# A change to a kernel

A Trainium2 kernel in Tile. Each change is traced through the code before it is run; then its result is given, and at the end why.

## The inputs

From the reference program:

~~~python
D_MODEL = 1024
BATCH = 1
SEQ = 512
DEPTH = 1
CHUNK = 64
Q_BLOCK = 128
HEAD_DIM = 64
N_HEADS_SB = 8
N_HEADS_FOX = 8
D_SB = N_HEADS_SB * HEAD_DIM
D_FOX = N_HEADS_FOX * HEAD_DIM
N_BRANCH = 2
IN_SIZES = (D_SB, D_SB, D_SB, D_SB,
            D_FOX, D_FOX, D_FOX, D_FOX,
            N_HEADS_FOX,
            N_BRANCH * D_MODEL)
D_IN = sum(IN_SIZES)
EPS = 1e-6
NEG_BIG = -1e30
N_MEM = 256
MIX_WIDTH = D_MODEL
DA_WIDTH = MIX_WIDTH // 2
CV_WIDTH = MIX_WIDTH - DA_WIDTH
DA_HEADS = 4
DA_VDIM = DA_WIDTH // DA_HEADS
DA_QKDIM = DA_VDIM // 2
ROT_DIM = DA_QKDIM // 4
ROPE_THETA = 500000.0
CV_KERNEL = 31
X_HEADS = 4
X_HEAD_DIM = D_MODEL // X_HEADS
D_FF = 2816
FFN_KERNEL = 3
Q_COLS = DA_HEADS * 2 * DA_QKDIM
K_COLS = DA_HEADS * 2 * DA_QKDIM
V_COLS = DA_HEADS * DA_VDIM
CV_COLS = 2 * CV_WIDTH
IN_COLS = Q_COLS + K_COLS + V_COLS + CV_COLS
_drawn_inputs = setup_inputs
def setup_inputs(seed=0):
    out = dict(first_inputs(seed))
    for name, value in second_inputs(seed + 1).items():
        if name != "x":
            out[name + "_2"] = value
    return out
def setup_inputs(seed=0):
    import zlib
    import numpy as np
    out = dict(_drawn_inputs(seed))
    spreads = {}
    factors = {'norm_g': 5.564,
     'b_gate': 8.0,
     'norm_mix_g_2': 3.1,
     'lam_q1_2': 8.0,
     'lam_k1_2': 2.839,
     'subln_g_2': 5.929,
     'cv_dw_b_2': 3.525,
     'cv_ln_g_2': 6.006,
     'cv_ln_b_2': 6.723,
     'norm_cross_g_2': 8.0,
     'norm_mem_g_2': 8.0,
     'norm_ffn_g_2': 3.988,
     'norm_final_g_2': 2.855}
    for name, (base, spread) in spreads.items():
        noise = np.random.default_rng([zlib.crc32(name.encode()), seed]).standard_normal(out[name].shape)
        drawn = base * np.exp(spread * noise) if base else spread * noise
        out[name] = __import__('jax').numpy.asarray(drawn.astype(out[name].dtype))
    for name, factor in factors.items():
        out[name] = (out[name] * factor).astype(out[name].dtype)
    return out
~~~

## The kernel

This version passes the check below. Parts that the changes do not touch are left out, as marked.

~~~python
from contextlib import ExitStack
import concourse.bass as bass
import concourse.tile as tile
from concourse import mybir
from concourse._compat import with_exitstack
F32 = mybir.dt.float32
F32R = mybir.dt.float32r
BF16 = mybir.dt.bfloat16
I32 = mybir.dt.int32
AF = mybir.ActivationFunctionType
ALU = mybir.AluOpType
AX = mybir.AxisListType
PSUM = bass.MemoryType.PSUM
DRAM = bass.MemoryType.DRAM
P = 128
T = 512
NT = 4
D = 1024
KD = 8
NM = 256
NF = 22
EPS = 1e-6
NEG = -1e30
LAM_INIT = 0.2
PI = 3.1415925
C2PI = (6.28125, 0.0019350051879882812, 3.019813448190689e-07)
CV_UNITS = (1, 1, 1, 1)
UNITS = {}
N_UNITS = 0
def _add(name, n):
    global N_UNITS
    UNITS[name] = N_UNITS
    N_UNITS += n
for _name, _n in (
    ("shift", 8), ("scale", 8), ("mgate", 8), ("va", 4), ("za", 4), ("zb", 4), ("qa", 4), ("ka", 4),
    ("wf", 1), ("vb", 4), ("qb", 4), ("kb", 4), ("g", 16), ("osb", 4), ("ofox", 4), ("wout", 8),
    ("u2", 8), ("cd", sum(CV_UNITS)), ("v2", 4), ("q2", 4), ("k2", 4), ("mk", 8), ("mv", 8), ("wo2c", 4), ("wo2a", 4), ("cq", 8), ("co", 8),
    ("up", 44), ("down", 24),
):
    _add(_name, _n)
VEC = {}
N_VEC = 0
def _vadd(name, n):
    global N_VEC
    VEC[name] = (N_VEC, n)
    N_VEC += n
# ... lines 47 to 52 left out
    _vadd(_name, _n)
CST = {"ident": (0, 128), "freq": (128, 8), "msb": (136, 128), "mfox": (264, 128), "sel": (392, 1024)}
N_CST = 1416
START_LO = "DDPPPPPPPP"
N_FRONT = 10
AR_BUFS = 8
SQ_AT = (0, 0, 1, 1, 2, 2, 3, 3)
ADA_LOADS = (2, 2, 2, 2, 2, 2)
ADA_AT = (1, 1, 2, 2, 3, 3, 4, 4, 5, 5, 6, 6, 7, 7, 8, 8)
NORM_AT = 4
H_AT = (6, 6, 7, 7, 8, 8, 9, 9)
SPINS = (0, 2, 2, 2, 2, 3, 3, 3, 3, 3)
B1_LO = "DP"
B2_LO = 24 * "P" + 5 * "DP"
SPIN = (6, 8)
DENSE_LO = "DP"
FFN_LO = "DP"
CONV_POOL = (8, 8, 8, 8)
QK_BUFS = 6
N_ZB = 3
TR_TAG = "pv"
HT_TAG = "z"
CP_BUFS = 5
END_POOL = ((), (2, 5))
END_PAIRS = (0, 2, 4, 6)
CQ_PS = "zlzlllll"
BLOCKS = ("q2:0 q2:1 k2:0 k2:1 u2:0 u2:4 v2:0 v2:1 u2:1 u2:5 cd:0 u2:2 u2:6 cd:1 q2:2 q2:3 k2:2 k2:3 cd:2 u2:3 u2:7 "
          "v2:2 v2:3 cd:3 mv:2 mv:3 mv:4 mv:5 mv:6 mv:7 wo2a:0 wo2a:1 wo2a:2 wo2a:3")
AFTER = {4: "q0", 5: "k0", 6: "s0", 7: "t0 q1", 8: "x0 k1", 9: "v0 s1", 10: "n0 t1", 11: "o0 x1", 12: "v1", 13: "n1",
         14: "o1", 18: "q2", 19: "k2", 20: "s2", 21: "t2 q3", 22: "x2 k3", 23: "v2 s3", 24: "n2 t3", 25: "o2 x3",
         26: "v3", 27: "n3", 28: "o3", 29: "l0 l1", 30: "l2", 31: "l3", 32: "l4"}
BACK_AT = 23
FILL_V, FILL_P = 4, 3
@with_exitstack
def block_kernel(ctx, tc, wts, vec, c_row, lam_v, cst, x_t, mem_t, pos, out):
    nc = tc.nc
    pe, act, dve, pool = nc.tensor, nc.scalar, nc.vector, nc.gpsimd
    def f32(ap):
        return ap.bitcast(F32)
    const = ctx.enter_context(tc.tile_pool(name="const", bufs=1))
    wrp = ctx.enter_context(tc.tile_pool(name="wr", bufs=3))
    whp = ctx.enter_context(tc.tile_pool(name="wh", bufs=3))
    wlp = ctx.enter_context(tc.tile_pool(name="wl", bufs=3))
    hp = ctx.enter_context(tc.tile_pool(name="h", bufs=24))
    smp = ctx.enter_context(tc.tile_pool(name="small", bufs=2))
    dramp = ctx.enter_context(tc.tile_pool(name="dram", bufs=1, space=DRAM))
    ps = ctx.enter_context(tc.tile_pool(name="ps", bufs=1, space=PSUM))
    def ps_lin(n=T):
        return ps.tile([P, n], F32, tag="lin", bufs=3, name="lin")
    def ps_z():
        return psz.tile([P, T], F32, tag="z", bufs=3, name="z")
    def ps_pv():
        return psz.tile([P, T], F32, tag="pv", bufs=1, name="pv")
    def ps_sm():
        return ps.tile([P, T], F32, tag="sm", bufs=1, name="sm")
    def htile(dt=F32R):
        return hp.tile([P, T], dt, tag="h", name="h")
    def mm(o, lhsT, rhs, start, stop):
        pe.matmul(o, lhsT=lhsT, rhs=rhs, start=start, stop=stop, skip_group_check=True)
    def load(i, n=D):
        raw = wrp.tile([P, D], F32, tag="wr", name="wr")
        nc.sync.dma_start(out=raw[:, :n], in_=wts[i, :, :n])
        return raw
    lo_on = {"D": dve, "P": pool}
    lo_seq = ["D", 0]
    def lo_engine():
        lo_seq[1] += 1
        return lo_on[lo_seq[0][lo_seq[1] % len(lo_seq[0])]]
    def split(raw, n=D):
        hi = whp.tile([P, D], F32R, tag="wh", name="wh")
        lo = wlp.tile([P, D], F32R, tag="wl", name="wl")
        act.copy(out=hi[:, :n], in_=raw[:, :n])
        lo_engine().tensor_tensor(out=lo[:, :n], in0=raw[:, :n], in1=f32(hi[:, :n]), op=ALU.subtract)
        return hi, lo
    def unit(name, j, n=D):
        return split(load(UNITS[name] + j, n), n)
    def mm3(o, wh, wl, xh, xl, start, stop):
        mm(o, wh, xh, start, False)
        mm(o, wh, xl, False, False)
        mm(o, wl, xh, False, stop)
    def lin_k(o, w, off, xs, start=True, stop=True):
        wh, wl = w
        n = len(xs)
        for j, (xh, xl) in enumerate(xs):
            c = slice(off + j * P, off + (j + 1) * P)
            mm3(o, wh[:, c], wl[:, c], xh, xl, start and j == 0, stop and j == n - 1)
    def chunk(name, c, xs, ps_=None):
        o = (ps_ or ps_lin)()
        lin_k(o, unit(name, c), 0, xs)
        return o
    def tok(name, xs, parts=(0,), ps_=None):
        banks = {p: [o(), o()] for p, o in zip(parts, ps_ or [ps_lin] * len(parts))}
        for kk in range(2):
            for p in parts:
                wh, wl = unit(name, 2 * p + kk)
                tok_unit(banks[p], wh, wl, kk, xs)
        return [banks[p] for p in parts]
# ... lines 150 to 162 left out
    def split_sb(src, hi=None, lo=None):
        hi = htile() if hi is None else hi
        lo = htile() if lo is None else lo
        act.copy(out=hi, in_=src)
        dve.tensor_tensor(out=lo, in0=src, in1=f32(hi), op=ALU.subtract)
        return hi, lo
    def scaled_split(src, g):
        hi, lo = htile(), htile()
        act.activation(out=hi, in_=src, func=AF.Identity, scale=g)
        dve.scalar_tensor_tensor(out=lo, in0=src, scalar=g, in1=f32(hi), op0=ALU.mult, op1=ALU.subtract)
        return hi, lo
    vecs = const.tile([P, N_VEC], F32, name="vecs")
    idf = const.tile([P, P + 8], F32, name="idf")
    start = ExitStack()
    st = start.enter_context(tc.tile_pool(name="start", bufs=1))
    xt0 = st.tile([P, KD, T], F32, name="xt0")
    def V(name, j=0, n=1):
        o = VEC[name][0] + j
        return vecs[:, o:o + n]
    def C(name):
        o, n = CST[name]
        return csts[:, o:o + n]
    ones = const.tile([P, P], F32, name="ones")
    warm = const.tile([P, 1], F32, name="warm")
    ident = idf[:, :P]
    freq = idf[:, P:]
    identb = const.tile([P, P], BF16, name="identb")
    identr = const.tile([P, P], F32R, name="identr")
    msb = const.tile([P, P], BF16, name="msb")
    mfox = const.tile([P, P], BF16, name="mfox")
    def col_sums(accs, ps_=None):
        o = (ps_ or ps_sm)()
        for a, acc in enumerate(accs):
            for i in range(NT):
                pe.matmul(o[:, a * NT + i:a * NT + i + 1], lhsT=acc[:, i * P:(i + 1) * P],
                          rhs=ones[:, 0:1], start=True, stop=True)
        return o[:, :len(accs) * NT]
    def rsq_v(o, v, eng=dve):
        w = o.shape[1]
        t = smp.tile([P, 16], F32, tag="rq", name="rq")[:, :w]
        act.activation(out=t, in_=v, func=AF.Sqrt)
        dve.reciprocal(out=o, in_=t)
        eng.tensor_tensor(out=t, in0=o, in1=o, op=ALU.mult)
        eng.tensor_tensor(out=t, in0=t, in1=v, op=ALU.mult)
        eng.tensor_scalar(out=t, in0=t, scalar1=-0.5, scalar2=1.5, op0=ALU.mult, op1=ALU.add)
        eng.tensor_tensor(out=o, in0=o, in1=t, op=ALU.mult)
    def rsq_bits(o, v, bank):
        w = o.shape[1]
        y = bank[:, 32:32 + w]
        t, g = (smp.tile([P, 16], F32, tag="rq" + n, name="rq")[:, :w] for n in "tg")
        dve.tensor_scalar(out=y.bitcast(I32), in0=v.bitcast(I32), scalar1=1, scalar2=None,
                          op0=ALU.arith_shift_right)
        dve.tensor_scalar(out=y.bitcast(I32), in0=y.bitcast(I32), scalar1=-1, scalar2=0x5F3759DF,
                          op0=ALU.mult, op1=ALU.add)
        dve.tensor_scalar(out=g, in0=v, scalar1=-0.5, scalar2=None, op0=ALU.mult)
        for n in range(3):
            dve.tensor_tensor(out=t, in0=y, in1=g, op=ALU.mult)
            dve.tensor_tensor(out=t, in0=t, in1=y, op=ALU.mult)
            dve.scalar_tensor_tensor(out=o if n == 2 else y, in0=t, scalar=1.5, in1=y, op0=ALU.add, op1=ALU.mult)
    def rsq(o, src, n, eng=dve):
        v = smp.tile([P, 16], F32, tag="rv", name="rv")[:, :o.shape[1]]
        dve.tensor_scalar(out=v, in0=src, scalar1=1.0 / n, scalar2=EPS, op0=ALU.mult, op1=ALU.add)
        rsq_v(o, v, eng)
    def bcast_split(col, nt=NT, eng=dve):
        ch = smp.tile([P, NT], F32R, tag="bch", name="bch")
        cl = smp.tile([P, NT], F32R, tag="bcl", name="bcl")
        act.copy(out=ch[:, :nt], in_=col)
        eng.tensor_tensor(out=cl[:, :nt], in0=col, in1=f32(ch[:, :nt]), op=ALU.subtract)
        return ch, cl
    def bcast_mm(col, b, nt=NT, eng=dve):
        ch, cl = col if isinstance(col, tuple) else bcast_split(col, nt, eng)
        for i in range(nt):
            o = b[:, i * P:(i + 1) * P]
            mm(o, ch[:, i:i + 1].to_broadcast([P, P]), identr, i == 0, False)
            mm(o, cl[:, i:i + 1].to_broadcast([P, P]), identr, False, i == nt - 1)
    def bcast(col, o, nt=NT, eng=dve, ps_=None):
        b = (ps_ or ps_sm)()
        bcast_mm(col, b, nt, eng)
        act.copy(out=o, in_=b[:, :nt * P])
    def add_squares(acc, src, first, scale=1.0):
        if first:
            act.activation(out=acc, in_=src, func=AF.Square, scale=scale)
        else:
            q = smp.tile([P, T], F32, tag="sq", name="sq")
            act.activation(out=q, in_=src, func=AF.Square, scale=scale)
            pool.tensor_tensor(out=acc, in0=acc, in1=q, op=ALU.add)
    kv_d = dramp.tile([4, P, D], F32, name="kv_d")
    ms_d = dramp.tile([8, P, T], F32, name="ms_d")
    ma_d = dramp.tile([KD, P, T], F32, name="ma_d")
    mrc = const.tile([P, 2], F32, name="mrc")
    mrb = const.tile([P, NM], F32, name="mrb")
    shift = const.tile([P, KD], F32, name="shift")
    gain = const.tile([P, KD], F32, name="gain")
    mgate = const.tile([P, KD], F32, name="mgate")
    stp = start.enter_context(tc.tile_pool(name="stp", bufs=1, space=PSUM))
    cb = stp.tile([P, D], F32, name="cb")
    xrb = stp.tile([P, T], F32, name="xrb")
    idle = stp.tile([P, T], F32, tag="idle", bufs=1, name="idle")
    zeros = st.tile([P, T], BF16, name="zeros")
    spun = [idle]
    def spin(n):
        for _ in range(n):
            pe.matmul(spun[0], lhsT=zeros[:, :P], rhs=zeros, start=True, stop=True, skip_group_check=True)
    crow = st.tile([1, D], F32, name="crow")
    ms, mt, raws = [], [], []
    def memory(j):
        raw = st.tile([P, D], F32, tag="mr", bufs=2, name="mr")
        nc.sync.dma_start(out=raw.rearrange("p (k m) -> p k m", k=4),
                          in_=mem_t.rearrange("(k p) m -> p k m", p=P)[:, 4 * j:4 * j + 4])
        raws.append(raw)
        for a in range(2):
            hi, lo = htile(), htile()
            src = raw[:, a * T:(a + 1) * T]
            for e in range(2):
# ... lines 277 to 282 left out
                ms.append((hi[:, m], lo[:, m]))
            mt.extend((hi, lo))
    def memory_squares():
        for raw in raws:
            act.activation(out=raw, in_=raw, func=AF.Square)
        s = raws[0]
        dve.tensor_tensor(out=s, in0=s, in1=raws[1], op=ALU.add)
        dve.tensor_tensor(out=s[:, :T], in0=s[:, :T], in1=s[:, T:], op=ALU.add)
        dve.tensor_tensor(out=mrb, in0=s[:, :NM], in1=s[:, NM:T], op=ALU.add)
    raw_of, split_of = {}, {}
    def mem_load(n):
        if n < N_FRONT:
            raw_of[n] = load(UNITS["mk"] + n)
    def mem_split(n):
        if n < N_FRONT:
            lo_seq[:] = START_LO[n], -1
            split_of[n] = split(raw_of.pop(n))
            mem_load(n + 3)
# ... lines 301 to 317 left out
        def out_():
            if kk:
                act.copy(out=q, in_=o)
                for i in range(2):
                    nc.gpsimd.dma_start(out=kv_d[2 + i, :, h * 256:(h + 1) * 256], in_=q[:, i * 256:(i + 1) * 256])
        return out_
    def mem_unit(n):
        q = st.tile([P, T], F32, tag="kvo", bufs=3, name="kvo") if n < 8 or n % 2 else None
        w = split_of.pop(n)
        if n >= 8:
            return memory_values(n - 8, w, ms, q)
        o = ps_lin()[:, :NM]
        lin_k(o, w, 0, ms)
        return lambda: (act.copy(out=q[:, :NM], in_=o),
                        nc.gpsimd.dma_start(out=kv_d[n // 4, :, (n % 4) * NM:(n % 4 + 1) * NM], in_=q[:, :NM]))
    mod = st.tile([P, 2 * KD], F32, name="mod")
    xacc = st.tile([P, T], F32, name="xacc")
    gain0 = st.tile([P, KD], F32, name="gain0")
    xrc = st.tile([P, NT], F32, name="xrc")
    ada_raw = []
    def ada_load():
        i = len(ada_raw)
        r = st.tile([P, D], F32, tag="ar", bufs=AR_BUFS, name="ar")
        nc.sync.dma_start(out=r, in_=wts[UNITS[("shift", "scale")[i % 2]] + i // 2])
        ada_raw.append(r)
    def ada(i):
        r, j, m = ada_raw[i], i // 2, mod[:, i:i + 1]
        dve.scalar_tensor_tensor(out=r, in0=r, scalar=1.0, in1=cb, op0=ALU.mult, op1=ALU.mult, accum_out=m)
        if i % 2 == 0:
            act.activation(out=shift[:, j:j + 1], in_=m, func=AF.Identity, bias=V("b_shift", j))
        else:
            act.activation(out=gain[:, j:j + 1], in_=m, func=AF.Identity, scale=V("norm_g", j),
                           bias=gain0[:, j:j + 1])
    def load_x(k):
        nc.sync.dma_start(out=xt0[:, k:k + 2], in_=x_t[k * P:(k + 2) * P].rearrange("(k p) t -> p k t", p=P))
    def squares_x(i):
        if i == 0:
            act.activation(out=xacc, in_=xt0[:, 0], func=AF.Square)
            return
        q = st.tile([P, T], F32, tag="xq", bufs=3, name="xq")
        act.activation(out=q, in_=xt0[:, i], func=AF.Square)
        dve.tensor_tensor(out=xacc, in0=xacc, in1=q, op=ALU.add)
    def token_h(j):
        sh = shift[:, j:j + 1]
        y = stp.tile([P, T], F32, tag="idle", bufs=1, name="y")
        dve.scalar_tensor_tensor(out=y, in0=xt0[:, j], scalar=gain[:, j:j + 1], in1=xrb, op0=ALU.mult, op1=ALU.mult)
        hi, lo = htile(), htile()
        act.activation(out=hi, in_=y, func=AF.Identity, bias=sh)
        hs.append((hi, lo))
        return lambda: dve.scalar_tensor_tensor(out=lo, in0=y, scalar=sh, in1=f32(hi), op0=ALU.add, op1=ALU.subtract)
    hs = []
    E_ = mybir.EngineType
    with tc.manual_schedule(engines={E_.PE, E_.Activation, E_.DVE, E_.Pool, E_.SP}):
        nc.sync.dma_start(out=vecs, in_=vec)
        nc.sync.dma_start(out=idf, in_=cst[:, :P + 8])
        nc.sync.dma_start(out=crow, in_=c_row)
        dve.memset(ones, 1.0)
        dve.memset(zeros, 0.0)
# ... lines 376 to 390 left out
        for _ in range(4):
            ada_load()
        mem_split(0)
        mem_split(1)
        spun[0] = ps_sm()
        rest = []
        for n in range(N_FRONT):
            if n < len(ADA_LOADS):
                for _ in range(ADA_LOADS[n]):
                    ada_load()
            mem_split(n + 2)
            for k in range(KD):
                if SQ_AT[k] == n:
                    squares_x(k)
            out_ = mem_unit(n)
            spin(SPINS[n])
            if n == NORM_AT:
                for i in range(NT):
# ... lines 409 to 423 left out
                    rest.append(token_h(j))
        rest.pop()()
        memory_squares()
    for i, t in enumerate(mt):
        nc.sync.dma_start(out=ms_d[i], in_=f32(t))
    csts = st.tile([P, D], F32, tag="ar", bufs=AR_BUFS, name="csts")
    nc.sync.dma_start(out=csts[:, :CST["sel"][0]], in_=cst[:, :CST["sel"][0]])
    dve.tensor_copy(out=identb, in_=ident)
    dve.tensor_copy(out=msb, in_=C("msb"))
    dve.tensor_copy(out=mfox, in_=C("mfox"))
    start.close()
    psz = ctx.enter_context(tc.tile_pool(name="psz", bufs=1, space=PSUM))
    ROWS = (((0, 0),), ((1, 0), (3, 384)), ((2, 0),))
    BW = (512, 512, 256)
    COLS = (((3, 0),), ((2, 0), (0, 384)), ((1, 0),))
    E, O = slice(0, 64), slice(64, 128)
    class Lows:
        def __init__(self, ap, n=2):
            self.t, self.n = [], 0
            for j in range(n):
                le, lo = (ap.tile([P, T], F32R, name=f"kl{j}{x}") for x in "eo")
                pool.memset(f32(le[O]), 0.0)
                pool.memset(f32(lo[E]), 0.0)
                self.t.append((le, lo))
        def next(self):
            self.n += 1
            return self.t[self.n % len(self.t)]
    def qk_tiles(ap, lows, n=8):
        return [ap.tile([P, T], F32R, tag="qk", bufs=n, name="qk") for _ in range(4)] + [lows.next()]
    def q_stack(o, scale, qe, qo):
        act.activation(out=qe[E], in_=o[E], func=AF.Copy, scale=scale)
        act.activation(out=qo[O], in_=o[O], func=AF.Copy, scale=scale)
        dve.scalar_tensor_tensor(out=qe[O], in0=o[E], scalar=scale, in1=f32(qe[E]), op0=ALU.mult, op1=ALU.subtract)
        dve.scalar_tensor_tensor(out=qo[E], in0=o[O], scalar=scale, in1=f32(qo[O]), op0=ALU.mult, op1=ALU.subtract)
    def k_stack(o, ke, ko, kl):
        act.copy(out=ke[E], in_=o[E])
        act.copy(out=ko[O], in_=o[O])
        nc.sync.dma_start(out=f32(ke[O]), in_=f32(ke[E]))
        nc.sync.dma_start(out=f32(ko[E]), in_=f32(ko[O]))
        dve.tensor_tensor(out=kl[0][E], in0=o[E], in1=f32(ke[E]), op=ALU.subtract)
        dve.tensor_tensor(out=kl[1][O], in0=o[O], in1=f32(ko[O]), op=ALU.subtract)
    def row_scores(zz, i, odd, qkt, mask, first, extra=None):
        qe, qo, ke, ko, kl = qkt
        q, k = (qo, ko) if odd else (qe, ke)
        t = slice(i * P, (i + 1) * P)
        mm(zz, q[:, t], k[:, i * P:], first, False)
        mm(zz, q[:, t], kl[odd][:, i * P:], False, False)
        if extra is not None:
            sel, f = extra
            mm(zz, sel, f[:, i * P:], False, False)
        mm(zz[:, :P], identb, mask, False, True)
    def transposed(pt, ap, ps_=ps_z, order=(0, 1, 2)):
        out_ = {}
        where = {i: (b, o) for b, parts in enumerate(ROWS) for i, o in parts}
        for b in order:
            parts = COLS[b]
# ... lines 480 to 485 left out
            hi = ap.tile([P, BW[b]], F32R, tag=f"th{b}", bufs=1, name="th")
            lo = ap.tile([P, BW[b]], F32R, tag=f"tl{b}", bufs=1, name="tl")
# ... lines 488 to 492 left out
    def p_tiles(ap):
        return [ap.tile([P, BW[b]], F32, tag=f"p{b}", bufs=2, name="p") for b in range(3)]
    b1 = ExitStack()
    b1p = b1.enter_context(tc.tile_pool(name="b1", bufs=1))
    gp = b1.enter_context(tc.tile_pool(name="gp", bufs=1))
    selr = gp.tile([P, 8, P], F32R, name="selr")
    sels = wrp.tile([P, D], F32, tag="wr", name="wr")
    nc.sync.dma_start(out=sels, in_=cst[:, CST["sel"][0]:])
    pool.tensor_scalar(out=selr.rearrange("p a b -> p (a b)"), in0=sels, scalar1=1.0, scalar2=None, op0=ALU.mult)
    at_st = ExitStack()
    ap = at_st.enter_context(tc.tile_pool(name="att", bufs=1))
    lows = Lows(ap)
    mixed = [ps_lin, ps_z]
    def ps_mixed():
        return mixed.pop()()
    def values(name, first=False):
        v = ap.tile([P, NT, 4, 4, 64], F32R, tag="v", name="v")
        if first:
            banks = tok(name, hs, (0, 1), (ps_z, ps_mixed))
        else:
            banks = tok(name, hs, (0,)) + tok(name, hs, (1,))
        for half in range(2):
            for tp, o in enumerate(banks[half]):
                for a in range(2):
                    i = 2 * tp + a
# ... lines 518 to 522 left out
    def silu(name, c):
        o = chunk(name, c, hs)
        t = ap.tile([P, T], F32, tag="zs", bufs=4, name="zs")
        act.activation(out=t, in_=o, func=AF.Sigmoid)
        dve.tensor_tensor(out=t, in0=o, in1=t, op=ALU.mult)
        return t
    def qk(qn, kn, c):
        qe, qo, ke, ko, kl = qkt = qk_tiles(ap, lows)
        q_stack(chunk(qn, c, hs), 0.125, qe, qo)
        k_stack(chunk(kn, c, hs), ke, ko, kl)
        return qkt
    def head_out(v, p, odd, tt, zs):
        pv = ps_pv()
        for c in (3, 2, 1, 0):
            w = (c + 1) * P
            vs = v[:, c, p, 2 * odd:2 * odd + 2].rearrange("p a d -> p (a d)")
            mm(pv[:, :w], vs, tt[c][0], c == 3, False)
            mm(pv[:, :w], vs, tt[c][1], False, c == 0)
        r, x = (O, E) if odd else (E, O)
        y = ap.tile([P, T], F32, tag="y", bufs=2, name="y")
        act.copy(out=y[r], in_=pv[x])
        dve.tensor_tensor(out=y[r], in0=pv[r], in1=y[r], op=ALU.add)
        pool.tensor_tensor(out=zs[r], in0=zs[r], in1=y[r], op=ALU.mult)
    def stick_head(qkt, v, p, odd, zs):
        pt = p_tiles(ap)
        for b, parts in enumerate(ROWS):
# ... lines 549 to 552 left out
            om = ap.tile([P, T], F32, tag="om", bufs=2, name="om")
            act.activation(out=om[:, :w], in_=z[:, :w], func=AF.Sigmoid, scale=-1.0)
            act.activation(out=pt[b], in_=z[:, :w], func=AF.Sigmoid)
            for i, o in parts:
                e = o + T - i * P - 1
                dve.tensor_tensor_scan(out=om[:, o:e], data0=om[:, o:e], data1=om[:, o:e], initial=1.0,
                                       op0=ALU.mult, op1=ALU.bypass)
                (dve if b == 0 else pool).tensor_tensor(out=pt[b][:, o + 1:e + 1], in0=pt[b][:, o + 1:e + 1],
                                                        in1=om[:, o:e], op=ALU.mult)
        head_out(v, p, odd, transposed(pt, ap), zs)
    ya = []
    nxt = qk("qa", "ka", 0)
    for p in range(4):
# ... lines 566 to 573 left out
        if p < 3:
            nxt = qk("qa", "ka", p + 1)
    o = ps_sm()
    for i in range(2):
        mm(o[:, i:i + 1], mrb[:, i * P:(i + 1) * P], ones[:, 0:1], True, True)
    rsq(mrc, o[:, :2], D)
    bcast(mrc, mrb, 2)
    lamt = smp.tile([P, T], F32, tag="sq", name="lamt")
    nc.sync.dma_start(out=lamt[:, :256], in_=lam_v)
    lv = lamt[:, :256].rearrange("p (a b d) -> p a b d", a=2, b=2)
    lw = lamt[:, 256:384].rearrange("p (a d) -> p a d", a=2)
    dve.tensor_tensor(out=lw, in0=lv[:, :, 0], in1=lv[:, :, 1], op=ALU.mult)
    lams = smp.tile([P, 2], F32, tag="nm2", bufs=4, name="lams")
    dve.tensor_reduce(out=lams, in_=lw, axis=AX.X, op=ALU.add)
    act.activation(out=lams, in_=lams, func=AF.Exp)
    nlam = const.tile([P, 1], F32, name="nlam")
    dve.tensor_tensor(out=nlam, in0=lams[:, 1:2], in1=lams[:, 0:1], op=ALU.subtract)
    dve.tensor_scalar(out=nlam, in0=nlam, scalar1=-LAM_INIT, scalar2=None, op0=ALU.add)
    posi = smp.tile([P, NT], I32, tag="posi", bufs=1, name="posi")
    nc.sync.dma_start(out=posi, in_=pos)
    posf = smp.tile([P, NT], F32, tag="posf", bufs=1, name="posf")
    dve.tensor_copy(out=posf, in_=posi)
    ang = smp.tile([P, NT, 8], F32, tag="ang", bufs=1, name="ang")
    rk = smp.tile([P, NT, 8], F32, tag="rk", bufs=1, name="rk")
    rkh = smp.tile([P, NT, 8], F32, tag="rkh", bufs=1, name="rkh")
    cosb = const.tile([P, NT, 8], F32, name="cosb")
    sinb = const.tile([P, NT, 8], F32, name="sinb")
    for i in range(NT):
        dve.tensor_scalar(out=ang[:, i], in0=freq, scalar1=posf[:, i:i + 1], scalar2=None, op0=ALU.mult)
    MAGIC = 12582912.0
    def ts(o, i, a, op):
        dve.tensor_scalar(out=o, in0=i, scalar1=a, scalar2=None, op0=op)
# ... lines 606 to 622 left out
    ft = gp.tile([P, T], F32, tag="f", bufs=3, name="ft")
    fm = gp.tile([P, T], F32, tag="f", bufs=3, name="fm")
    nF = gp.tile([P, T], F32R, name="nF")
# ... lines 626 to 633 left out
    fh = gp.tile([P, T], F32R, tag="f", bufs=3, name="fh")
# ... lines 635 to 638 left out
    def gate_chunk(c):
        o = chunk("g", c, hs)
        t = gp.tile([P, T], F32, tag="gt", bufs=8, name="gt")
        act.activation(out=t, in_=o, func=AF.Sigmoid, bias=V("b_gate", c))
        return t
    g0 = []
    def gate_ada(q):
        acc = gp.tile([P, 256], F32, tag="acc", bufs=2, name="acc")
        for kk in range(2):
            r = load(UNITS["mgate"] + 2 * q + kk)
            for j in range(4):
                k = 4 * kk + j
                w = r[:, j * 256:(j + 1) * 256]
                if k == 0:
                    dve.tensor_scalar(out=acc, in0=w, scalar1=V("c", k), scalar2=None, op0=ALU.mult)
                else:
                    dve.scalar_tensor_tensor(out=acc, in0=w, scalar=V("c", k), in1=acc, op0=ALU.mult, op1=ALU.add)
        o = ps_sm()
        for a in range(2):
            mm(o[:, a:a + 1], acc[:, a * P:(a + 1) * P], ones[:, 0:1], True, True)
        dve.tensor_tensor(out=mgate[:, 2 * q:2 * q + 2], in0=o[:, :2], in1=V("b_mgate", 2 * q, 2), op=ALU.add)
    def first_branch(j):
        w = unit("osb", j)
        for b in range(2):
            o = ps_lin()
            lin_k(o, w, b * 512, ya)
            c = 2 * j + b
            dve.tensor_tensor(out=g0[c], in0=o, in1=g0[c], op=ALU.mult)
            nc.sync.dma_start(out=ma_d[c], in_=g0[c])
    def fox_head(qkt, v, p, odd, zs):
        pt = p_tiles(ap)
        for b, parts in enumerate(ROWS):
# ... lines 671 to 674 left out
            for i, o in parts:
                zz = z[:, o:o + T - i * P]
                pp = pt[b][:, o:o + T - i * P]
                nm = smp.tile([P, 1], F32, tag="nm", bufs=4, name="nm")
                dve.reduce_max(out=nm, in_=zz, axis=AX.X, negate=True)
                sm = smp.tile([P, 1], F32, tag="smc", bufs=4, name="smc")
# ... lines 681 to 703 left out
    xr_st = ctx.enter_context(tc.tile_pool(name="xres", bufs=1, side="right"))
    xr = xr_st.tile([P, KD, T], F32, name="xr")
    for k in range(0, KD, 4):
        nc.sync.dma_start(out=xr[:, k:k + 4], in_=x_t[k * P:(k + 4) * P].rearrange("(k p) t -> p k t", p=P))
    lo_seq[:] = DENSE_LO, -1
    merged = []
    for j in range(4):
        w = unit("ofox", j)
        for b in range(2):
# ... lines 713 to 715 left out
            ma = gp.tile([P, T], F32, tag="f", bufs=3, name="ma")
            nc.sync.dma_start(out=ma, in_=ma_d[c])
            dve.tensor_tensor(out=g1[c], in0=o, in1=g1[c], op=ALU.mult)
            dve.tensor_tensor(out=g1[c], in0=g1[c], in1=ma, op=ALU.add)
            merged.append(split_sb(g1[c]))
    gfm = const.tile([P, KD], F32, name="gfm")
    dve.tensor_tensor(out=gfm, in0=V("final_g", 0, KD), in1=V("g_mix", 0, KD), op=ALU.mult)
    nacc = xr_st.tile([P, 2, T], F32, name="nacc")
# ... lines 724 to 732 left out
    r1c = const.tile([P, NT], F32, name="r1c")
    r12c = const.tile([P, NT], F32, name="r12c")
    rb = xr_st.tile([P, 2, T], F32, name="rb")
    cs = col_sums([nacc[:, 0], nacc[:, 1]])
    t4 = const.tile([P, NT], F32, name="t4")
    t5 = const.tile([P, NT], F32, name="t5")
# ... lines 739 to 743 left out
    rsq_v(r1c, t4)
    r1b = ps_pv()
    bcast_mm(r1c, r1b)
    b2 = ExitStack()
    b2p = b2.enter_context(tc.tile_pool(name="b2", bufs=1))
    PADW = T + 30
# ... lines 750 to 752 left out
    sg8 = b2p.tile([P, 1], F32, name="sg8")
    dve.tensor_scalar(out=sg8, in0=V("subln"), scalar1=1.0 - LAM_INIT, scalar2=None, op0=ALU.mult)
    v2h = b2p.tile([P, NT, T], F32R, name="v2h")
    v2l = b2p.tile([P, NT, T], F32R, name="v2l")
# ... lines 757 to 760 left out
    fill_v, fill_p = [], []
    def fill(n, q=fill_v):
        for _ in range(min(n, len(q))):
            q.pop(0)()
# ... lines 765 to 767 left out
    def names():
        for b in BLOCKS.split():
            n, j = b.split(":")
            yield n, int(j)
    blocks = list(names())
    raw_of, split_of, banks = {}, {}, {}
    def block_load(i):
        if i < len(blocks):
            raw_of[i] = load(UNITS[blocks[i][0]] + blocks[i][1])
    def block_split(i):
        if i < len(blocks):
            lo_seq[:] = B2_LO[i], -1
            split_of[i] = split(raw_of.pop(i))
            block_load(i + 3)
    ms2 = []
    def memory_back():
        for i in range(4):
            hi, lo = htile(), htile()
            nc.sync.dma_start(out=f32(hi), in_=ms_d[2 * i])
            nc.sync.dma_start(out=f32(lo), in_=ms_d[2 * i + 1])
            ms2.extend((hi[:, e * NM:(e + 1) * NM], lo[:, e * NM:(e + 1) * NM]) for e in range(2))
    def projected(name, half, kk, w):
# ... lines 790 to 794 left out
        for tp, o in enumerate(banks.pop(name)):
            if name == "v2":
                for a in range(2):
                    i = 2 * tp + a
# ... lines 799 to 811 left out
            ta, tb = (smp.tile([P, 2, 4, 8], F32, tag="ro" + x, bufs=1, name="ro") for x in "ab")
            t1, t2 = og[:, :, :, 0:8], og[:, :, :, 8:16]
            dve.tensor_tensor(out=ta, in0=t2, in1=sb_, op=ALU.mult)
            dve.tensor_tensor(out=tb, in0=t1, in1=sb_, op=ALU.mult)
            dve.tensor_tensor(out=t1, in0=t1, in1=cb, op=ALU.mult)
            dve.tensor_tensor(out=t2, in0=t2, in1=cb, op=ALU.mult)
            dve.tensor_tensor(out=g[:, :, :, 0:8], in0=t1, in1=ta, op=ALU.subtract)
            dve.tensor_tensor(out=g[:, :, :, 8:16], in0=t2, in1=tb, op=ALU.add)
            rows_of.setdefault((name, half), []).append(qs)
    rows_of, later = {}, []
    def glu(j, w):
# ... lines 823 to 825 left out
        if j < 4:
            cp = cps[c] = b2p.tile([P, PADW], F32, tag="cp", bufs=CP_BUFS, name="cp")
# ... lines 828 to 831 left out
        sg = b2p.tile([P, T], F32, tag="cpr", bufs=2, name="sg")
        dve.tensor_tensor(out=sg, in0=o, in1=rb[:, 0], op=ALU.mult)
        def gate():
            act.activation(out=sg, in_=sg, func=AF.Sigmoid)
            pool.tensor_tensor(out=cp[:, :T], in0=cp[:, :T], in1=sg, op=ALU.mult)
        def parts():
            xs = tuple(b2p.tile([P, PADW], F32R, tag=t, bufs=2, name=t) for t in ("cph", "cpl"))
            gates[c] = split_sb(cp, *xs)
        later.extend((gate, parts))
    conv_units = [(c, g) for c in range(4) for g in range(CV_UNITS[c])]
    sums = {}
    def conv(n, w):
        c, g = conv_units[n]
        cp = cps[c]
        xh, xl = gates[c]
        def tap(j):
            return cp[:, 30 - j:30 - j + T], V("cv_w", c * 31 + j)
        if g == 0:
            fill(99)
            sums[c] = ps_sm()
        cz = sums[c]
        lin_k(cz, w, 0, [(xh[:, 30 - j:30 - j + T], xl[:, 30 - j:30 - j + T]) for j in range(8 * g, 8 * g + 8)],
              start=g == 0, stop=g == CV_UNITS[c] - 1)
# ... lines 855 to 857 left out
        def pool_tap(j):
            x_, w_ = tap(j)
            if j == 31 - npool:
                act.activation(out=cb_, in_=x_, func=AF.Identity, scale=w_, bias=V("cv_b", c))
            else:
                pr = b2p.tile([P, T], F32, tag="cpr", bufs=2, name="cpr")
                act.activation(out=pr, in_=x_, func=AF.Copy, scale=w_)
                pool.tensor_tensor(out=cb_, in0=cb_, in1=pr, op=ALU.add)
            left[c] -= 1
        def vector_tap(j):
            x_, w_ = tap(j)
            dve.scalar_tensor_tensor(out=cz, in0=x_, scalar=w_, in1=cz, op0=ALU.mult, op1=ALU.add)
        def last():
            while left[c]:
                fill(1, fill_p)
            ca = b2p.tile([P, PADW], F32, tag="cp", bufs=CP_BUFS, name="ca")[:, :T]
            dve.tensor_tensor(out=ca, in0=cz, in1=cb_, op=ALU.add)
            cacc.append(ca)
            if c:
                dve.tensor_tensor(out=csum, in0=cacc[0] if c == 1 else csum, in1=ca, op=ALU.add)
        npool = left[c] = CONV_POOL[c]
        fill_p.extend(lambda j=j: pool_tap(j) for j in range(31 - npool, 31))
        fill_v.extend(lambda j=j: vector_tap(j) for j in range(8 * CV_UNITS[c], 31 - npool))
        fill_v.append(last)
    def norm_mean():
        o = lns["mean"] = ps_z()
        pe.matmul(o, lhsT=ones, rhs=csum, start=True, stop=True)
    def norm_squares():
        for c in range(4):
            dve.scalar_tensor_tensor(out=cacc[c], in0=lns["mean"], scalar=-1.0 / T, in1=cacc[c],
                                     op0=ALU.mult, op1=ALU.add)
            q = b2p.tile([P, T], F32, tag="p0", bufs=4, name="q")
            act.activation(out=q, in_=cacc[c], func=AF.Square)
            if c:
                dve.tensor_tensor(out=csum, in0=q0 if c == 1 else csum, in1=q, op=ALU.add)
            q0 = q
    def norm_var():
        lvar = lns["var"] = ps_z()
        for i in range(NT):
            pe.matmul(lvar[:, i:i + 1], lhsT=csum[:, i * P:(i + 1) * P], rhs=ones[:, 0:1], start=True, stop=True)
        muc = b2p.tile([P, NT], F32, name="muc")
        v = lvar[:, 16:16 + NT]
        dve.tensor_scalar(out=v, in0=lvar[:, :NT], scalar1=1.0 / T, scalar2=EPS, op0=ALU.mult, op1=ALU.add)
        rsq_bits(muc, v, lvar)
        lns["r"] = bcast_split(muc)
    def norm_bcast():
        lns["b"] = ps_z()
        bcast_mm(lns["r"], lns["b"])
    def norm_out():
        for c in range(4):
            dve.tensor_tensor(out=cacc[c], in0=cacc[c], in1=lns["b"], op=ALU.mult)
            act.activation(out=cacc[c], in_=cacc[c], func=AF.Silu, scale=V("ln_g", c), bias=V("ln_b", c))
            y2c.append(split_sb(cacc[c]))
    heads = [{} for _ in range(4)]
    def head_t(h, name):
        z = (ps_pv if h % 2 else ps_z)()
        qs, a = rows_of[name, h // 2], h % 2
        for i in range(NT):
            pe.transpose(z[:, i * P:(i + 1) * P], qs[i // 2][:, i % 2, a * P:(a + 1) * P], ident)
        return z
    def step_q(h):
        d = heads[h]
        d["q"] = [b2p.tile([P, T], F32R, tag="qk", bufs=QK_BUFS, name="qk") for _ in range(2)]
        q_stack(head_t(h, "q2"), 0.125, *d["q"])
    def step_k(h):
        d = heads[h]
        d["k"] = [b2p.tile([P, T], F32R, tag="qk", bufs=QK_BUFS, name="qk") for _ in range(2)] + [lows2.next()]
        k_stack(head_t(h, "k2"), *d["k"])
        d["pt"], d["pq"] = ([b2p.tile([P, BW[b]], F32, tag=f"p{b}", bufs=4, name="p") for b in range(3)]
                            for _ in range(2))
        d["s0"] = smp.tile([P, NT], F32, tag="s0", name="s0")
    def rows(h, bs):
# ... lines 930 to 932 left out
        for b in bs:
            if BW[b] <= 256:
                z = ps_z()
                zz[b] = z[:, :256], z[:, 256:]
            else:
                zz[b] = ps_z(), ps_z()
            for m in (1, 0):
# ... lines 940 to 942 left out
        tiles = sorted((i, b, o) for b in bs for i, o in ROWS[b])
        for i, b, o in tiles:
            n = slice(o, o + T - i * P)
            nm = smp.tile([P, 2], F32, tag="nm2", bufs=4, name="nm2")
            s_ = small[i] = smp.tile([P, 1], F32, tag="smc", bufs=4, name="smc")
            for m in (1, 0):
                dve.reduce_max(out=nm[:, m:m + 1], in_=zz[b][m][:, n], axis=AX.X, negate=True)
                if m:
                    act.activation(out=pq[b][:, n], in_=zz[b][1][:, n], func=AF.Exp, bias=nm[:, 1:2], accum_out=s_)
                else:
                    act.activation(out=zz[b][0][:, n], in_=zz[b][0][:, n], func=AF.Exp, bias=nm[:, 0:1],
                                   accum_out=s0[:, i:i + 1])
        fill(2 if len(bs) == 1 else 1)
        for i, b, o in tiles:
            n, s_ = slice(o, o + T - i * P), small[i]
# ... lines 958 to 961 left out
    def step_x(h):
        heads[h]["tt"] = transposed(heads[h]["pt"], b2p, order=(2, 1, 0))
    def step_v(h):
        d = heads[h]
        tt, pv = d["tt"], ps_pv()
        for c in (3, 2, 1, 0):
            hc = slice(h * P, (h + 1) * P)
            mm3(pv[:, :(c + 1) * P], v2h[:, c, hc], v2l[:, c, hc], tt[c][0], tt[c][1], c == 3, c == 0)
        d["ah"] = b2p.tile([P, T], F32, tag="at", bufs=1, name="ah")
        d["aq"] = smp.tile([P, T], F32, tag="sq", name="aq")
        act.activation(out=d["aq"], in_=pv, func=AF.Square)
        act.copy(out=d["ah"], in_=pv)
        act.activation(out=d["s0"], in_=d["s0"], func=AF.Square, scale=EPS ** 0.5)
    def step_n(h):
        d = heads[h]
        o = ps_lin()
        cs = col_sums([d["aq"]], lambda: o)
        v = o[:, 16:16 + NT]
        dve.scalar_tensor_tensor(out=v, in0=cs, scalar=1.0 / P, in1=d["s0"], op0=ALU.mult, op1=ALU.add)
        rsq_bits(d["s0"], v, o)
        d["s0"] = bcast_split(d["s0"])
    def step_o(h):
        d = heads[h]
        b = ps_lin()
        bcast_mm(d["s0"], b)
        dve.tensor_tensor(out=b, in0=d["ah"], in1=b, op=ALU.mult)
        y2a.append(scaled_split(b, sg8))
    def out_a(j, w):
        for b in range(2):
            c = 2 * j + b
            o = (ps_lin, ps_z)[b]()
            lin_k(o, w, b * 512, y2a)
            dve.tensor_tensor(out=xr[:, c], in0=o, in1=xr[:, c], op=ALU.add)
# ... lines 995 to 997 left out
    with tc.manual_schedule(engines={E_.PE, E_.Activation, E_.DVE, E_.Pool}):
# ... lines 999 to 1002 left out
        for i, (name, j) in enumerate(blocks):
            if i == BACK_AT:
                memory_back()
            block_split(i + 2)
            w = split_of.pop(i)
            if name == "u2":
                glu(j, w)
            elif name == "cd":
                conv(j, w)
            elif name == "wo2a":
                out_a(j, w)
            elif name == "mv":
                memory_values(j, w, ms2, smp.tile([P, T], F32, tag="sq", name="kvo") if j % 2 else None)()
            else:
                projected(name, j // 2, j % 2, w)
            for st_ in AFTER.get(i, "").split():
                if st_ == "l0":
                    fill(99)
                if st_[0] == "l":
                    norm[int(st_[1])]()
                else:
                    steps[st_[0]](int(st_[1]))
            if later:
                later.pop(0)()
            fill(FILL_V)
            fill(FILL_P, fill_p)
    lo_seq[:] = DENSE_LO, -1
    us = []
# ... lines 1031 to 1044 left out
    b3p = b3.enter_context(tc.tile_pool(name="b3", bufs=1))
    kvs = []
    for i in range(4):
        raw = wrp.tile([P, D], F32, tag="wr", name="wr")
        nc.sync.dma_start(out=raw, in_=kv_d[i])
        hi = b3p.tile([P, D], F32R, name=f"kvh{i}")
        lo = b3p.tile([P, D], F32R, name=f"kvl{i}")
# ... lines 1052 to 1062 left out
    def cross_q(h):
        qh = []
        for a in range(2):
            o = chunk("cq", 2 * h + a, us, CQ_PS[2 * h + a] == "z" and ps_z)
            qf = b3p.tile([P, T], F32, tag="qf", bufs=2, name="qf")
            dve.scalar_tensor_tensor(out=qf, in0=o, scalar=1.0 / 16.0, in1=rb[:, 0], op0=ALU.mult, op1=ALU.mult)
            hi, lo = (b3p.tile([P, T], F32R, tag="cq", bufs=8, name="cq") for _ in range(2))
            qh.append(split_sb(qf, hi=hi, lo=lo))
        return qh
    def cross_head(h, qh):
        pt = b3p.tile([P, NT, NM], F32, tag="pt", bufs=2, name="pt")
        for tp in range(2):
# ... lines 1075 to 1084 left out
            nm = smp.tile([P, 2], F32, tag="nm2", bufs=4, name="nm2")
            z3 = z.rearrange("p (a b) -> p a b", a=2)
            dve.reduce_max(out=nm, in_=z3, axis=AX.X, negate=True)
            sm = smp.tile([P, 2], F32, tag="sm2", bufs=4, name="sm2")
# ... lines 1089 to 1096 left out
        for j in range(2):
# ... lines 1098 to 1100 left out
            hi = b3p.tile([P, T], F32R, tag="pth", bufs=3, name="pth")
            lo = b3p.tile([P, T], F32R, tag="ptl", bufs=3, name="ptl")
# ... lines 1103 to 1127 left out
    b4p = b4.enter_context(tc.tile_pool(name="b4", bufs=1))
    zs = []
    lo_seq[:] = FFN_LO, -1
    def ztile(i):
        if i < 4:
            return htile()
        return b4p.tile([P, T], F32R, tag="zz", bufs=2 * (NF - 4), name="zz")
    def conv3(c):
        o = chunk("up", c, us)
        up = b4p.tile([P, T + 2], F32, tag="up", bufs=2, name="up")
        pool.memset(up[:, T:], 0.0)
        dve.tensor_tensor(out=up[:, :T], in0=o, in1=rb[:, 0], op=ALU.mult)
        r = b4p.tile([P, T], F32, tag="cv", bufs=3, name="cv")
        act.activation(out=r, in_=up[:, 2:], func=AF.Copy, scale=V("ffn_w", c * 3))
        for j in (1, 2):
            dve.scalar_tensor_tensor(out=r, in0=up[:, 2 - j:2 - j + T], scalar=V("ffn_w", c * 3 + j), in1=r,
                                     op0=ALU.mult, op1=ALU.add)
        return r
# ... lines 1146 to 1164 left out
    H = T // 2
    ks = [(last[k // 8], k % 8, zs[k]) for k in range(NF)]
    halves = (slice(0, H), slice(H, T))
    def end_products(o, half, lo, hi):
        for k in range(lo, hi):
            (wh, wl), j, (xh, xl) = ks[k]
            c, t = slice(j * P, (j + 1) * P), halves[half]
            mm3(o, wh[:, c], wl[:, c], xh[:, t], xl[:, t], k == 0, k == NF - 1)
    def end_squares(o, half):
        xc = xr[:, KD - 1, halves[half]]
        dve.tensor_tensor(out=xc, in0=o, in1=xc, op=ALU.add)
        q = smp.tile([P, T], F32, tag="sq", name="sq")[:, :H]
        act.activation(out=q, in_=xc, func=AF.Square)
        return q
    def end_sums(cs, src, first):
        for i in range(2):
            mm(cs[:, i:i + 1], src[:, i * P:(i + 1) * P], ones[:, 0:1], first and i == 0, not first)
    def end_norm(cs, half):
        rc = r1c[:, 2 * half:2 * half + 2]
        rsq(rc, cs[:, :2], D)
        return bcast_split(rc, 2)
# ... lines 1186 to 1202 left out
        o0, o1, c0, c1 = ps_lin(), ps_lin(), ps_sm(), ps_z()
        o0, o1 = o0[:, :H], o1[:, :H]
# ... lines 1205 to 1225 left out
    def cols(w):
        k, n = w.shape
        return w.reshape(k // P, P, n // P, P).transpose(2, 1, 0, 3).reshape(n // P, P, k)
    def halves(w):
        n = w.shape[1]
        return w.reshape(2, 4, P, n // 256, 256).transpose(3, 0, 2, 1, 4).reshape(n // 128, P, D)
# ... lines 1232 to 1249 left out
    cd = np.zeros((sum(CV_UNITS), P, 8, P), np.float32)
# ... lines 1251 to 1270 left out
    def put(name, v):
        o, n = VEC[name]
        vec[:, o:o + n] = v.reshape(n, P).T
# ... lines 1274 to 1311 left out
def _build(arrays):
    import concourse.bacc as _bacc
    nc = _bacc.Bacc("TRN2", target_bir_lowering=False, num_devices=1)
    ins, args = {}, []
    for name, a in arrays.items():
        ins[f"in_{name}"] = a
        args.append(nc.dram_tensor(f"in_{name}", a.shape, mybir.dt.from_np(a.dtype), kind="ExternalInput").ap())
    args.append(nc.dram_tensor("out_0", (D, T), F32, kind="ExternalOutput").ap())
    with tile.TileContext(nc, schedule_with_timeline_sim=True) as tc:
        block_kernel(tc, *args)
    return nc, ins
def kernel(**inputs):
    import numpy as np
    from concourse.bass_utils import run_bass_kernel_spmd as _run
    nc, ins = _build(_layout({k: np.asarray(v) for k, v in inputs.items()}))
    r = _run(nc, [ins], core_ids=[0])
    return np.ascontiguousarray(r.results[0]["out_0"].T[::-1])[None]
~~~

## The check

Each version is built for the chip and then run in the instruction-level simulator with its race detector on. The run must end, and the outputs must be finite and agree with the reference within bounds. A version can fail by a data race, a semaphore race, a deadlock, NaN or inf, wrong values, a read of memory that it has not written, or a refusal by the build. The simulator fills memory that was never written with NaN and refuses most reads of bytes that still belong to an earlier tile. Tile gives a tile its slot at its first write; tiles of one tag take their slots in the order in which the code first writes them, while other ready work may be reordered; a deadlock over slots is found when the kernel is built. The race detector takes semaphore waits and drains, with what follows from them, as order. Queue order serves between TensorE's matmuls and transposes, except in the row-tile case below; on another engine it does not order a compute instruction's write after an earlier compute instruction's read, whatever the distance. It also counts as data races, when nothing orders them, two engines on one PSUM bank and 32-partition quadrant, reads included; two matmuls from different row tiles of one tiling mode into one bank and quadrant; and two Pool instructions in which different Q7 cores both read or both write the same 16 partitions, the cores being counted from each operand's start partition. A wait on an engine's compute instruction covers its earlier compute instructions. Most reads of SBUF or PSUM bytes last written under another tensor's name are refused, padding included.

## Change 1, to the kernel above

~~~diff
--- before.py
+++ after.py
@@ -53,7 +53,7 @@
     _vadd(_name, _n)
 CST = {"ident": (0, 128), "freq": (128, 8), "msb": (136, 128), "mfox": (264, 128), "sel": (392, 1024)}
 N_CST = 1416
-START_LO = "DDPPPPPPPP"
+START_LO = "DDDPPPPPPP"
 N_FRONT = 10
 AR_BUFS = 8
 SQ_AT = (0, 0, 1, 1, 2, 2, 3, 3)
@@ -63,7 +63,7 @@
 H_AT = (6, 6, 7, 7, 8, 8, 9, 9)
 SPINS = (0, 2, 2, 2, 2, 3, 3, 3, 3, 3)
 B1_LO = "DP"
-B2_LO = 24 * "P" + 5 * "DP"
+B2_LO = 23 * "P" + "DPPDPDPDPDP"
 SPIN = (6, 8)
 DENSE_LO = "DP"
 FFN_LO = "DP"
@@ -76,12 +76,12 @@
 END_POOL = ((), (2, 5))
 END_PAIRS = (0, 2, 4, 6)
 CQ_PS = "zlzlllll"
-BLOCKS = ("q2:0 q2:1 k2:0 k2:1 u2:0 u2:4 v2:0 v2:1 u2:1 u2:5 cd:0 u2:2 u2:6 cd:1 q2:2 q2:3 k2:2 k2:3 cd:2 u2:3 u2:7 "
-          "v2:2 v2:3 cd:3 mv:2 mv:3 mv:4 mv:5 mv:6 mv:7 wo2a:0 wo2a:1 wo2a:2 wo2a:3")
+BLOCKS = ("q2:0 q2:1 k2:0 k2:1 u2:0 u2:4 v2:0 v2:1 u2:1 u2:5 cd:0 q2:2 q2:3 k2:2 k2:3 cd:1 u2:2 u2:6 v2:2 u2:3 u2:7 "
+          "v2:3 cd:2 mv:2 mv:3 cd:3 mv:4 mv:5 wo2a:0 wo2a:1 mv:6 mv:7 wo2a:2 wo2a:3")
 AFTER = {4: "q0", 5: "k0", 6: "s0", 7: "t0 q1", 8: "x0 k1", 9: "v0 s1", 10: "n0 t1", 11: "o0 x1", 12: "v1", 13: "n1",
-         14: "o1", 18: "q2", 19: "k2", 20: "s2", 21: "t2 q3", 22: "x2 k3", 23: "v2 s3", 24: "n2 t3", 25: "o2 x3",
-         26: "v3", 27: "n3", 28: "o3", 29: "l0 l1", 30: "l2", 31: "l3", 32: "l4"}
-BACK_AT = 23
+         14: "o1", 15: "q2", 16: "k2", 17: "s2", 18: "t2 q3", 19: "x2 k3", 20: "s3", 21: "t3", 22: "v2 x3", 23: "n2 v3",
+         24: "o2 n3", 25: "o3", 30: "l0 l1", 31: "l2", 32: "l3 l4"}
+BACK_AT = 22
 FILL_V, FILL_P = 4, 3
 @with_exitstack
 def block_kernel(ctx, tc, wts, vec, c_row, lam_v, cst, x_t, mem_t, pos, out):
@@ -398,10 +398,10 @@
             if n < len(ADA_LOADS):
                 for _ in range(ADA_LOADS[n]):
                     ada_load()
-            mem_split(n + 2)
             for k in range(KD):
                 if SQ_AT[k] == n:
                     squares_x(k)
+            mem_split(n + 2)
             out_ = mem_unit(n)
             spin(SPINS[n])
             if n == NORM_AT:
@@ -424,8 +424,8 @@
                     rest.append(token_h(j))
         rest.pop()()
         memory_squares()
-    for i, t in enumerate(mt):
-        nc.sync.dma_start(out=ms_d[i], in_=f32(t))
+        for i, t in enumerate(mt):
+            nc.sync.dma_start(out=ms_d[i], in_=f32(t))
     csts = st.tile([P, D], F32, tag="ar", bufs=AR_BUFS, name="csts")
     nc.sync.dma_start(out=csts[:, :CST["sel"][0]], in_=cst[:, :CST["sel"][0]])
     dve.tensor_copy(out=identb, in_=ident)
@@ -578,7 +578,7 @@
         mm(o[:, i:i + 1], mrb[:, i * P:(i + 1) * P], ones[:, 0:1], True, True)
     rsq(mrc, o[:, :2], D)
     bcast(mrc, mrb, 2)
-    lamt = smp.tile([P, T], F32, tag="sq", name="lamt")
+    lamt = gp.tile([P, T], F32, tag="f", bufs=3, name="lamt")
     nc.sync.dma_start(out=lamt[:, :256], in_=lam_v)
     lv = lamt[:, :256].rearrange("p (a b d) -> p a b d", a=2, b=2)
     lw = lamt[:, 256:384].rearrange("p (a d) -> p a d", a=2)
@@ -589,7 +589,7 @@
     nlam = const.tile([P, 1], F32, name="nlam")
     dve.tensor_tensor(out=nlam, in0=lams[:, 1:2], in1=lams[:, 0:1], op=ALU.subtract)
     dve.tensor_scalar(out=nlam, in0=nlam, scalar1=-LAM_INIT, scalar2=None, op0=ALU.add)
-    posi = smp.tile([P, NT], I32, tag="posi", bufs=1, name="posi")
+    posi = gp.tile([P, NT], I32, name="posi")
     nc.sync.dma_start(out=posi, in_=pos)
     posf = smp.tile([P, NT], F32, tag="posf", bufs=1, name="posf")
     dve.tensor_copy(out=posf, in_=posi)
@@ -847,8 +847,9 @@
         def tap(j):
             return cp[:, 30 - j:30 - j + T], V("cv_w", c * 31 + j)
         if g == 0:
-            fill(99)
-            sums[c] = ps_sm()
+            if c < 3:
+                fill(99)
+            sums[c] = (ps_pv if c == 3 else ps_sm)()
         cz = sums[c]
         lin_k(cz, w, 0, [(xh[:, 30 - j:30 - j + T], xl[:, 30 - j:30 - j + T]) for j in range(8 * g, 8 * g + 8)],
               start=g == 0, stop=g == CV_UNITS[c] - 1)
~~~

### Trace

1. The diff in order, without judgement.
   - `START_LO` index 2: P to D, so one front-unit low half moves from Pool to DVE.
   - `B2_LO`: 23 P, then `DPPDPDPDPDP`. It sets the low-half engine per block.
   - `BLOCKS`, `AFTER`, `BACK_AT`: block order, head-step order, and the reload of `ms_d` at 22 instead of 23. Touches tags `qk`, `p*`, `th*`, `tl*`, `at`, `cp`, `h` and banks `pv`, `z`, `lin`, `sm`.
   - `mem_split(n + 2)` moves behind `squares_x`.
   - The `ms_d` stores move inside the first manual schedule.
   - `lamt` moves from `smp` tag `sq` to `gp` tag `f`; `posi` moves to `gp`.
   - `conv`: chunk 3 takes `ps_pv` and skips `fill(99)`.

2. `START_LO` and the split order. `lo_seq[:] = START_LO[n], -1` followed by one `lo_engine()` call gives index 0, so unit 2 uses DVE. Its operands are SBUF tiles `raw`, `hi`, `lo`, legal on DVE. `split_of[n + 2]` is first popped two trips later, so writing it after `squares_x` still precedes the pop. Closed.

3. The `ms_d` stores. The tiles in `mt` are filled by `memory(j)` before this loop, and SP is among the schedule's engines. The read back in `memory_back` names the same `ms_d[i]`, so Tile sees the dependence. Closed.

4. `lamt`. Tag `f` has three slots, first written in the order `lamt`, `ft`, `fm`, `fh`. The fourth can take `lamt`'s slot; `lamt`'s last read is the reduction `dve.tensor_reduce(out=lams, in_=lw...)`, before `fh`. The DMA fills columns 0 to 255, `lw` fills 256 to 383, and only these are read. `posi` grows `gp` by a few bytes and is written by its own DMA. Closed.

5. Lengths. Both block lists hold 34 entries, and 23 + 11 = 34 matches `B2_LO`. New indices: 10 cd:0, 11-14 q2 and k2 second halves, 15 cd:1, 16-17 u2:2 and u2:6, 18 v2:2, 19-20 u2:3 and u2:7, 21 v2:3, 22 cd:2, 23-24 mv:2 and mv:3, 25 cd:3, 26-27 mv, 28-29 wo2a, 30-31 mv, 32-33 wo2a. `B2_LO[23]` = D, 24 and 25 = P, 26 = D.

6. Producers ahead of steps. `q2` at 15 follows q2:3 at 12; `k2` at 16 follows k2:3 at 14; `v2` at 22 follows v2:3 at 21. wo2a:0 at 28 follows `o3` at 25. Memory tiles are reloaded at 22, after the last projection at 21, and mv starts at 23. Closed as far as printed; `projected` and `rows` are partly left out.

7. Does conv 3 without `fill(99)` mix with conv 2? Conv 2 queues taps 8 to 22 (15) plus `last`, 16 entries, and 8 pool taps. After block 22: 4 and 3 gone; after 23: 8 and 6; after 24: 12 and 8. Block 25 appends conv 3, then `fill(4)` runs the last three taps and `last` of conv 2 before `fill(FILL_P, fill_p)` starts conv 3's pool taps. So the older `cb_` is read before the newer one is written, whatever its buffer count. `cz` and `cp` are locals of each call. Closed.

8. The `pv` bank. Users from block 13 on, in order: `q3` at 18, `k3` at 19, `v2` at 22, `v3` at 23, then conv 3 at 25. Each earlier user's readers are written before the next user, and none follows conv 3 in this loop. Closed.

9. Head tiles. `qk` has 6 slots: head 2 holds 4, `q3` takes two, and `k3` at 19 follows `t2` at 18. `th`/`tl` have one buffer, and block 22 runs `v2` before `x3`. These close.

10. Does `at` with one buffer survive the same order? `d["ah"] = b2p.tile([P, T], F32, tag="at", bufs=1, name="ah")` is written in `step_v` by `act.copy(out=d["ah"], in_=pv)` and read only in `step_o` by `dve.tensor_tensor(out=b, in0=d["ah"], in1=b, op=ALU.mult)`. The `steps` table is left out, but its letters pair with the functions `step_q` to `step_o`.
   - Heads 0 and 1: v0 at 9, o0 at 11, v1 at 12. The read precedes the next write.
   - Heads 2 and 3: v2 at 22, n2 then v3 at 23, o2 at 24. The write of head 3's `ah` is placed before head 2's read.
   - So head 3's copy on ACT must wait for the release of head 2's `ah`, which comes with the DVE multiply of `o2`.

11. Could `o2` simply run while ACT waits? Its statistic is split in `n2`, before `v3`, so the ACT copy to `ch` is already ahead. But the loop stands in `tc.manual_schedule` with PE, Activation, DVE and Pool, so the written order holds on ACT and DVE. The Trainium skill's PSUM page states that ScalarE and VectorE queues are strict FIFO, so nothing behind a waiting entry overtakes it.
   - Block 24 starts with `block_split(26)`. Its `act.copy(out=hi...)` stands on ACT behind head 3's `ah` copy.
   - `B2_LO[26]` is D, so `lo` is computed on DVE from `f32(hi)` and stands ahead of `o2`'s multiply, which comes only in the steps after block 24's work.
   - Cycle: `ah` of head 3 waits for `o2`'s multiply; that waits behind `lo(26)` on DVE; `lo(26)` waits for `hi(26)`; that waits behind `ah` of head 3 on ACT.
   No instruction in it can go first. Were `lo(26)` on Pool, this link would be absent; here it is on DVE.

12. Remaining: `cp` with 5 slots. Order cp0, cp1, ca0, cp2, then ca1 and cp3 in either order: the sixth reuses cp0, read out by block 13; ca2 reuses cp1, ca3 reuses cp2 after conv 2's `last`. Norm steps: conv 3's queue empties around block 29, and `l0` at 30 calls `fill(99)` first. Closed.

13. Weighing. The other hunks close. The single-buffered `at` is asked for by `v3` before `o2` frees it, and the ACT and DVE orders shut the cycle. It does not depend on timing, so a deadlock over the slot is forecast, probably found when the kernel is built. The remaining doubt is whether the manual schedule keeps exactly the written order.

Verdict before the run: it deadlocks (chance of passing: 5 in 100).

### Result

The version deadlocked.

~~~text
DeadlockException: Deadlock detected!
Tile wr_6816 (needed by I-6817, InstDMACopy from kernel.py::114) is waiting for a slot of tag 'wr' (without tag= or offset=, a tile's tag is its name) of pool 'wr' (bufs=3); all of that tag's slots are held by wr_6515, wr_6645, wr_6730.
Tile ah_6794 (needed by I-6797, InstTensorCopy from kernel.py::974) is waiting for a slot of tag 'at' of pool 'b2' (bufs=1); all of that tag's slots are held by ah_6685.
Tile pv_6900 (needed by I-6901, InstMatmult from kernel.py::111) is waiting for a slot of tag 'pv' (without tag= or offset=, a tile's tag is its name) of pool 'psz' (bufs=1); all of that tag's slots are held by pv_6781.
If the tiles on a line above must be live at the same time, raise bufs= for their tag or give some of them another tag.
  line 1327, in kernel: nc, ins = _build(_layout({k: np.asarray(v) for k, v in inputs.items()}))
  line 1321, in _build: with tile.TileContext(nc, schedule_with_timeline_sim=True) as tc:
~~~

## Trying a fix

Steps 10 and 11 found it: ah_6794 is head 3's, ah_6685 is head 2's, which the `o2` multiply still has to read. pv_6900 is conv 3's bank behind head 3's pv_6781. wr_6816 is likely a later weight load stuck behind the splits. `v3` must follow `o2`.

~~~diff
--- before.py
+++ after.py
@@ -80,6 +80,6 @@
           "v2:3 cd:2 mv:2 mv:3 cd:3 mv:4 mv:5 wo2a:0 wo2a:1 mv:6 mv:7 wo2a:2 wo2a:3")
 AFTER = {4: "q0", 5: "k0", 6: "s0", 7: "t0 q1", 8: "x0 k1", 9: "v0 s1", 10: "n0 t1", 11: "o0 x1", 12: "v1", 13: "n1",
-         14: "o1", 15: "q2", 16: "k2", 17: "s2", 18: "t2 q3", 19: "x2 k3", 20: "s3", 21: "t3", 22: "v2 x3", 23: "n2 v3",
-         24: "o2 n3", 25: "o3", 30: "l0 l1", 31: "l2", 32: "l3 l4"}
+         14: "o1", 15: "q2", 16: "k2", 17: "s2", 18: "t2 q3", 19: "x2 k3", 20: "s3", 21: "t3", 22: "v2 x3", 23: "n2",
+         24: "o2 v3", 25: "n3", 26: "o3", 30: "l0 l1", 31: "l2", 32: "l3 l4"}
 BACK_AT = 22
 FILL_V, FILL_P = 4, 3
~~~

`o2` now stands before `v3`, so one `at` slot serves and no SBUF is added. Conv 3 at 25 takes `pv` after `v3` at 24, whose two readers are already written. `o3` at 26 precedes wo2a:0 at 28. The split of block 26 stands ahead of both steps. The risk left is a second fault in the new block order, in left-out lines, or a race that the deadlock hid. Chance of passing: 80 in 100.

The patched version passed the check.

The run confirms that with `v3` written after `o2` one `at` slot serves, for the check; the patched version was not run on a chip. It cures the fault with no added slot. It gives up `v3` beside `n2`, and moves `n3` and `o3` one block later. `bufs=2` on `ah` is another place, untested, at the price of SBUF. That `wr_6816` followed from the splits was inferred.

## Why change 1 failed

The rule, from the message and the code: with one `at` slot, the next head's `ah` may be written only where the previous head's read can still be reached. Inside `tc.manual_schedule` the order on each listed engine is the written one. Before the change `AFTER` had `25: "o2 x3", 26: "v3"`, so head 2's read stood ahead of head 3's write.

On a chip. The build stops while the instructions are being ordered, so no program exists and nothing reaches a chip.

The trace in hindsight. Steps 10 and 11 decided it. The result settles step 13's doubt as far as this cycle needs: the written order held.

Step 12 is false in "then ca1 and cp3 in either order". Conv 1's 16 entries go at least 4 a trip in trips 15 to 18, so `ca1` is written by trip 18 and `cp3` only at block 19. Its conclusion stands: the sixth tile, `cp3`, reuses `cp0`.

Step 6 rested partly on the left-out `projected` and `rows`, step 10 on the left-out `steps` table. The patched version passed with the change's other hunks in place, so the deadlock hid no second fault that this check finds.

To carry over. When steps of a software pipeline are reordered under a manual schedule, check for each tag whether the last read of a tile is written before the write that takes over its slot. Where it is not, follow what stands between them on both engines' queues: the order deadlocks if the read cannot run until that write has run, directly or through other waits.
